# Scheduling of the transposes that feed the norms after a projection: PSUM bank order, the PE and Activation waits around it, and the progress semaphore

A Trainium2 kernel in raw Bass, reviewed for correctness before it was run.

## The reference

~~~python
import math
import jax, jax.numpy as jnp
from jax import lax
import numpy as np
D_MODEL = 1024
BATCH = 1
SEQ = 256
DEPTH = 4
N_MIXERS = 3
Q_BLOCK = 128
RMS_EPS = 1e-6
SB_HEADS = 16
SB_HEAD_DIM = D_MODEL // SB_HEADS
S5_GROUP = 16
S5_GROUPS = D_MODEL // S5_GROUP
S5_STATE = 64
S5_DT_MIN = 1e-3
S5_DT_MAX = 1e-1
MLA_HEADS = 16
MLA_NOPE = 64
MLA_ROPE = 32
MLA_V = 64
MLA_Q_RANK = 384
MLA_KV_RANK = 256
ROPE_THETA = 10000.0
D_FF = 2816
N_EXPERTS = 8
TOP_K = 2
D_FF_EXPERT = 1408
N_SB = (DEPTH + 2) // 3
N_S5 = (DEPTH + 1) // 3
N_MLA = DEPTH // 3
N_DENSE = (DEPTH + 1) // 2
N_MOE = DEPTH // 2
kernel_name = 'hybrid_stickbreak_s5_mla_moe_trunk'
def rms_norm(x, g):
    xf = x.astype(jnp.float32)
    y = xf * lax.rsqrt(jnp.mean(xf * xf, axis=-1, keepdims=True) + RMS_EPS)
    return (y * g.astype(jnp.float32)).astype(x.dtype)
def stick_breaking_attention(h, w_qkv, w_o):
    b, l, _ = h.shape
    qkv = (h @ w_qkv).reshape(b, l, 3, SB_HEADS, SB_HEAD_DIM)
    q, k, v = qkv[:, :, 0], qkv[:, :, 1], qkv[:, :, 2]
    scale = SB_HEAD_DIM ** -0.5
    outs = []
    for start in range(0, l, Q_BLOCK):
        end = start + Q_BLOCK
        z = jnp.einsum('bqhd,bkhd->bhqk', q[:, start:end], k[:, :end]).astype(jnp.float32) * scale
        strict = jnp.arange(end)[None, :] < jnp.arange(start, end)[:, None]
        log_one_minus = jnp.where(strict, jax.nn.log_sigmoid(-z), 0.0)
        tail = lax.cumsum(log_one_minus, axis=3, reverse=True) - log_one_minus
        weights = jnp.where(strict, jnp.exp(jax.nn.log_sigmoid(z) + tail), 0.0)
        outs.append(jnp.einsum('bhqk,bkhd->bqhd', weights.astype(v.dtype), v[:, :end]))
    o = jnp.concatenate(outs, axis=1).reshape(b, l, SB_HEADS * SB_HEAD_DIM)
    return o @ w_o
def _complex_affine_combine(prev, nxt):
    a1r, a1i, b1r, b1i = prev
    a2r, a2i, b2r, b2i = nxt
    ar = a2r * a1r - a2i * a1i
    ai = a2r * a1i + a2i * a1r
    br = a2r * b1r - a2i * b1i + b2r
    bi = a2r * b1i + a2i * b1r + b2i
    return (ar, ai, br, bi)
def s5_layer(h, lam_re, lam_im, log_dt, b_re, b_im, c_re, c_im, d_skip, w_glu):
    f32 = jnp.float32
    bsz, l, _ = h.shape
    lam_re = lam_re.astype(f32)
    lam_im = lam_im.astype(f32)
    dt = jnp.exp(log_dt.astype(f32))[:, None]
    mag = jnp.exp(lam_re * dt)
    ang = lam_im * dt
    a_re, a_im = mag * jnp.cos(ang), mag * jnp.sin(ang)
    den = lam_re * lam_re + lam_im * lam_im
    num_re = a_re - 1.0
    f_re = (num_re * lam_re + a_im * lam_im) / den
    f_im = (a_im * lam_re - num_re * lam_im) / den
    b_re = b_re.astype(f32)
    b_im = b_im.astype(f32)
    bb_re = f_re[..., None] * b_re - f_im[..., None] * b_im
    bb_im = f_re[..., None] * b_im + f_im[..., None] * b_re
    u = h.reshape(bsz, l, S5_GROUPS, S5_GROUP).astype(f32)
    bu_re = jnp.einsum('blgc,gpc->lbgp', u, bb_re)
    bu_im = jnp.einsum('blgc,gpc->lbgp', u, bb_im)
    a_re_t = jnp.broadcast_to(a_re, (l, 1) + a_re.shape)
    a_im_t = jnp.broadcast_to(a_im, (l, 1) + a_im.shape)
    _, _, x_re, x_im = lax.associative_scan(_complex_affine_combine, (a_re_t, a_im_t, bu_re, bu_im), axis=0)
    y = (jnp.einsum('lbgp,gcp->blgc', x_re, c_re.astype(f32))
         - jnp.einsum('lbgp,gcp->blgc', x_im, c_im.astype(f32)))
    y = y.reshape(bsz, l, D_MODEL) + d_skip.astype(f32) * h.astype(f32)
    y = jax.nn.gelu(y).astype(h.dtype)
    val, gate = jnp.split(y @ w_glu, 2, axis=-1)
    return val * jax.nn.sigmoid(gate)
def apply_rope(t, cos, sin):
    half = t.shape[-1] // 2
    t1 = t[..., :half].astype(jnp.float32)
    t2 = t[..., half:].astype(jnp.float32)
    return jnp.concatenate([t1 * cos - t2 * sin, t1 * sin + t2 * cos], axis=-1).astype(t.dtype)
def mla_attention(h, w_in, q_norm, w_q_b, kv_norm, w_kv_b, w_o, cos, sin):
    b, l, _ = h.shape
    c = h @ w_in
    q_c = c[..., :MLA_Q_RANK]
    kv_c = c[..., MLA_Q_RANK:MLA_Q_RANK + MLA_KV_RANK]
    k_rope = apply_rope(c[..., MLA_Q_RANK + MLA_KV_RANK:], cos, sin)
    q = (rms_norm(q_c, q_norm) @ w_q_b).reshape(b, l, MLA_HEADS, MLA_NOPE + MLA_ROPE)
    q_nope = q[..., :MLA_NOPE]
    q_rope = apply_rope(q[..., MLA_NOPE:], cos[:, None, :], sin[:, None, :])
    kv = (rms_norm(kv_c, kv_norm) @ w_kv_b).reshape(b, l, MLA_HEADS, MLA_NOPE + MLA_V)
    k_nope, v = kv[..., :MLA_NOPE], kv[..., MLA_NOPE:]
    scale = (MLA_NOPE + MLA_ROPE) ** -0.5
    outs = []
    for start in range(0, l, Q_BLOCK):
        end = start + Q_BLOCK
        s = (jnp.einsum('bqhd,bkhd->bhqk', q_nope[:, start:end], k_nope[:, :end])
             + jnp.einsum('bqhr,bkr->bhqk', q_rope[:, start:end], k_rope[:, :end])).astype(jnp.float32) * scale
        causal = jnp.arange(end)[None, :] <= jnp.arange(start, end)[:, None]
        p = jax.nn.softmax(jnp.where(causal, s, -jnp.inf), axis=-1)
        outs.append(jnp.einsum('bhqk,bkhv->bqhv', p.astype(v.dtype), v[:, :end]))
    o = jnp.concatenate(outs, axis=1).reshape(b, l, MLA_HEADS * MLA_V)
    return o @ w_o
def swiglu(h, w_gate_up, w_down):
    g, u = jnp.split(h @ w_gate_up, 2, axis=-1)
    return (jax.nn.silu(g) * u) @ w_down
def moe_swiglu(h, w_router, b_router, w_gate_up, w_down):
    b, l, d = h.shape
    hf = h.reshape(b * l, d)
    logits = (hf @ w_router).astype(jnp.float32) + b_router.astype(jnp.float32)
    top_v, top_i = lax.top_k(logits, TOP_K)
    top_w = jax.nn.softmax(top_v, axis=-1)
    gates = jnp.sum(jax.nn.one_hot(top_i, N_EXPERTS, dtype=jnp.float32) * top_w[..., None], axis=1)
    out = jnp.zeros((b * l, d), jnp.float32)
    for e in range(N_EXPERTS):
        out = out + gates[:, e:e + 1] * swiglu(hf, w_gate_up[e], w_down[e]).astype(jnp.float32)
    return out.astype(h.dtype).reshape(b, l, d)
def setup_inputs(seed: int = 0) -> dict:
    key = jax.random.key(seed)
    ks = iter(jax.random.split(key, 32))
    f32 = jnp.float32
    def nrm(shape, scale):
        return jax.random.normal(next(ks), shape, f32) * scale
    def gain(shape):
        return 1.0 + 0.05 * jax.random.normal(next(ks), shape, f32)
    state_idx = jnp.arange(S5_STATE, dtype=f32)
    return {
        'x': nrm((BATCH, SEQ, D_MODEL), 1.0),
        'norm_mix': gain((DEPTH, D_MODEL)),
        'norm_ffn': gain((DEPTH, D_MODEL)),
        'final_norm': gain((D_MODEL,)),
        'sb_w_qkv': nrm((N_SB, D_MODEL, 3 * D_MODEL), D_MODEL ** -0.5),
        'sb_w_o': nrm((N_SB, D_MODEL, D_MODEL), D_MODEL ** -0.5),
        's5_lambda_re': -0.5 + 0.01 * jax.random.normal(next(ks), (N_S5, S5_GROUPS, S5_STATE), f32),
        's5_lambda_im': math.pi * state_idx + 0.01 * jax.random.normal(next(ks), (N_S5, S5_GROUPS, S5_STATE), f32),
        's5_log_dt': jax.random.uniform(next(ks), (N_S5, S5_GROUPS), f32, math.log(S5_DT_MIN), math.log(S5_DT_MAX)),
        's5_b_re': nrm((N_S5, S5_GROUPS, S5_STATE, S5_GROUP), (2 * S5_GROUP) ** -0.5),
        's5_b_im': nrm((N_S5, S5_GROUPS, S5_STATE, S5_GROUP), (2 * S5_GROUP) ** -0.5),
        's5_c_re': nrm((N_S5, S5_GROUPS, S5_GROUP, S5_STATE), S5_STATE ** -0.5),
        's5_c_im': nrm((N_S5, S5_GROUPS, S5_GROUP, S5_STATE), S5_STATE ** -0.5),
        's5_d': nrm((N_S5, D_MODEL), 1.0),
        's5_w_glu': nrm((N_S5, D_MODEL, 2 * D_MODEL), D_MODEL ** -0.5),
        'mla_w_in': nrm((N_MLA, D_MODEL, MLA_Q_RANK + MLA_KV_RANK + MLA_ROPE), D_MODEL ** -0.5),
        'mla_q_norm': gain((N_MLA, MLA_Q_RANK)),
        'mla_w_q_b': nrm((N_MLA, MLA_Q_RANK, MLA_HEADS * (MLA_NOPE + MLA_ROPE)), MLA_Q_RANK ** -0.5),
        'mla_kv_norm': gain((N_MLA, MLA_KV_RANK)),
        'mla_w_kv_b': nrm((N_MLA, MLA_KV_RANK, MLA_HEADS * (MLA_NOPE + MLA_V)), MLA_KV_RANK ** -0.5),
        'mla_w_o': nrm((N_MLA, MLA_HEADS * MLA_V, D_MODEL), (MLA_HEADS * MLA_V) ** -0.5),
        'ffn_w_gate_up': nrm((N_DENSE, D_MODEL, 2 * D_FF), D_MODEL ** -0.5),
        'ffn_w_down': nrm((N_DENSE, D_FF, D_MODEL), D_FF ** -0.5),
        'moe_w_router': nrm((N_MOE, D_MODEL, N_EXPERTS), D_MODEL ** -0.5),
        'moe_b_router': nrm((N_MOE, N_EXPERTS), 0.01),
        'moe_w_gate_up': nrm((N_MOE, N_EXPERTS, D_MODEL, 2 * D_FF_EXPERT), D_MODEL ** -0.5),
        'moe_w_down': nrm((N_MOE, N_EXPERTS, D_FF_EXPERT, D_MODEL), D_FF_EXPERT ** -0.5),
    }
def reference(x, norm_mix, norm_ffn, final_norm, sb_w_qkv, sb_w_o,
              s5_lambda_re, s5_lambda_im, s5_log_dt, s5_b_re, s5_b_im, s5_c_re, s5_c_im, s5_d, s5_w_glu,
              mla_w_in, mla_q_norm, mla_w_q_b, mla_kv_norm, mla_w_kv_b, mla_w_o,
              ffn_w_gate_up, ffn_w_down, moe_w_router, moe_b_router, moe_w_gate_up, moe_w_down):
    l = x.shape[1]
    pos = jnp.arange(l, dtype=jnp.float32)
    inv_freq = ROPE_THETA ** (-jnp.arange(0, MLA_ROPE, 2, dtype=jnp.float32) / MLA_ROPE)
    ang = pos[:, None] * inv_freq[None, :]
    cos, sin = jnp.cos(ang), jnp.sin(ang)
    for i in range(DEPTH):
        h = rms_norm(x, norm_mix[i])
        kind, slot = i % N_MIXERS, i // N_MIXERS
        if kind == 0:
            m = stick_breaking_attention(h, sb_w_qkv[slot], sb_w_o[slot])
        elif kind == 1:
            m = s5_layer(h, s5_lambda_re[slot], s5_lambda_im[slot], s5_log_dt[slot], s5_b_re[slot], s5_b_im[slot],
                         s5_c_re[slot], s5_c_im[slot], s5_d[slot], s5_w_glu[slot])
        else:
            m = mla_attention(h, mla_w_in[slot], mla_q_norm[slot], mla_w_q_b[slot], mla_kv_norm[slot],
                              mla_w_kv_b[slot], mla_w_o[slot], cos, sin)
        x = x + m.astype(x.dtype)
        h = rms_norm(x, norm_ffn[i])
        if i % 2 == 0:
            f = swiglu(h, ffn_w_gate_up[i // 2], ffn_w_down[i // 2])
        else:
            f = moe_swiglu(h, moe_w_router[i // 2], moe_b_router[i // 2], moe_w_gate_up[i // 2], moe_w_down[i // 2])
        x = x + f.astype(x.dtype)
    return rms_norm(x, final_norm)
_drawn_inputs = setup_inputs
def setup_inputs(seed=0):
    import zlib
    import numpy as np
    out = dict(_drawn_inputs(seed))
    spreads = {}
    factors = {'s5_lambda_re': 8.0, 'mla_q_norm': 3.749}
    for name, (base, spread) in spreads.items():
        noise = np.random.default_rng([zlib.crc32(name.encode()), seed]).standard_normal(out[name].shape)
        drawn = base * np.exp(spread * noise) if base else spread * noise
        out[name] = __import__('jax').numpy.asarray(drawn.astype(out[name].dtype))
    for name, factor in factors.items():
        out[name] = (out[name] * factor).astype(out[name].dtype)
    return out
~~~

## The kernel before

This version failed with a data race:

~~~text
PsumBankConflict: PSUM bank conflict (core 0): Activation READ(PS) and the earlier PE WRITE(PS) both use PSUM bank 6, partitions 0-31, and nothing orders them: the earlier instruction is PE instruction #819 and engine Activation is only synchronized with PE instructions through #811. Two engines may not access one 2048-byte PSUM bank within the same 32-partition quadrant at the same time, reads included and whether or not their bytes overlap (here partitions 0-127 on PE and 0-127 on Activation): the bank is one single-ported RAM per partition and the hardware does not arbitrate. On trn2 the NEFF runs to completion and NRT reports TRAINIUM_NC_ERROR_TYPE_PSUM_COLLISION (NRT_EXEC_COMPLETED_WITH_ERR, code 1004), a colliding read can return corrupted data and a colliding Activation or DVE write is mostly dropped; measured for every pairing of a PE write, an Activation read or write and a DVE read or write in one block, clean across quadrants and across banks. Order the two with a semaphore wait, or put them on different banks. (neuron-cc's scheduler fences such pairs, in a pass concourse does not run; Tile serializes the accesses to each PSUM bank.)
Prior Instruction I-6286 :  PE Matmult out=[dt.float32@PS_set+3456:[[4096, 128], [1, 128]]] in=[dt.float32@cst_set:[[1092, 128], [1, 128]], dt.float32@x_set+1536:[[2048, 128], [1, 128]]] start_tensor_calc=True stop_tensor_calc=True is_transpose=True tile_size=(128, 128) tile_position=(0, 0)  update:S[nrm_tp]++1
[cut]
~~~

Parts that the change does not touch are left out, as marked.

~~~python
from contextlib import ExitStack
import numpy as np
import concourse.bass as bass
from concourse import mybir
F32 = mybir.dt.float32
F32R = mybir.dt.float32r
U32 = mybir.dt.uint32
I32 = mybir.dt.int32
ALU = mybir.AluOpType
ACT = mybir.ActivationFunctionType
AX = mybir.AxisListType
P = 128
D = 1024
L = 256
TT = L // P
KC = D // P
EPS = 1e-6
HEADS, HD = 16, 64
PAIRS = HEADS // 2
NOPE, ROPE, MV = 64, 32, 64
QR, KVR = 384, 256
QH = NOPE + ROPE
MLA_SCALE = float(QH) ** -0.5
ST = 32
SG, SS = 16, 64
FF, FE, NE = 2816, 1408, 8
W = 384
SLOT = KC * W
RAW, SPL = 4, 3
NEG = -1.0e30
CAP = P
C_ID, C_POW, C_TRI, C_ONE, C_CAUSAL, C_IOTA, C_LOWER, C_ONES, C_COS, C_SIN = (
    0, 128, 132, 260, 388, 516, 772, 900, 1028, 1060)
C_FIRST = 132
C_END = 1092
TWO_PI = 2.0 * np.pi
PI_A = 6.28125
PI_B = float(np.float32(np.round((TWO_PI - PI_A) * 2 ** 22) / 2 ** 22))
PI_C = float(TWO_PI - PI_A - PI_B)
PI_MAX = 3.1415925
# ... lines 41 to 83 left out
def weight_pieces():
# ... lines 85 to 89 left out
    def add_ffn(gu, down, ix, half):
        cols = widths(half)
        for kind, j in ffn_order(len(cols)):
            c0, cw = cols[j]
            if kind == "d":
# ... lines 95 to 97 left out
    def mark(name):
        base[name] = len(pieces)
    DCOLS = widths(D)
    def add_sb(a):
        mark(f"sb{a}")
        for i in range(3):
            add_cols("sb_w_qkv", (a,), D, [(i * D + c, w) for c, w in DCOLS])
        add_cols("sb_w_o", (a,), D, DCOLS)
    def add_dense(f):
        mark(f"dense{f}")
# ... lines 108 to 114 left out
    mark("s5")
    for c0, cw in DCOLS:
        add_cols("s5_w_glu", (0,), D, [(c0, cw), (D + c0, cw)])
    add_moe(0)
    mark("mla")
    add_cols("mla_w_in", (0,), D, [(0, QR), (QR, KVR + ROPE)])
    for half in range(2):
        add_cols("mla_w_q_b", (0,), QR, [(half * 768, 768)])
        add_cols("mla_w_kv_b", (0,), KVR, [(half * 1024, 1024)])
    add_cols("mla_w_o", (0,), D, DCOLS)
    add_dense(1)
    add_sb(1)
# ... lines 127 to 131 left out
def lay_out_weights(inputs):
    pieces, _ = weight_pieces()
    laid = np.zeros((len(pieces), P, SLOT), np.float32)
    for p0, (name, ix, r0, nr, c0, nc_) in enumerate(pieces):
        a = inputs[name][ix][r0:r0 + nr, c0:c0 + nc_]
        laid[p0, :, 0:nr // P * nc_] = a.reshape(nr // P, P, nc_).transpose(1, 0, 2).reshape(P, -1)
    return laid
def hybrid_trunk(nc, consts, gain_cols, w_all, x_in, norm_mix, norm_ffn, final_norm, lam_re_in, lam_im_in,
# ... lines 140 to 142 left out
    DCOLS = widths(D)
    GU_D, GU_E = widths(FF), widths(FE)
    MOE_PIECES = 3 * len(GU_E)
    assert MOE_PIECES % RAW == 0 and MOE_PIECES % SPL == 0
    NP = len(pieces)
    with ExitStack() as ctx:
        def sb(name, shape, dt=F32):
            return ctx.enter_context(nc.sbuf_tensor(name, shape, dt))
        sems = {}
        def sem(name):
            sems[name] = ctx.enter_context(nc.semaphore(name))
            return sems[name]
        PS = ctx.enter_context(nc.psum_tensor("PS", [P, 8, 512], F32))
# ... lines 156 to 176 left out
        def stage(*tensors):
            made = {}
            with ExitStack() as scope:
                for name, shape, dt in tensors:
                    made[name] = scope.enter_context(nc.sbuf_tensor(name, shape, dt))
            return made
        H = ("h", [P, TT, D], F32)
# ... lines 184 to 187 left out
        KB = 256
# ... lines 189 to 201 left out
                    ("sgl", [P, TT, W], F32), ("prod", [P, TT, W], F32),
                    ("pad_s5", [P, 3 * KB], F32),
                    ("decay", [P, 2, 4, L // 4], F32), ("kb", [P, 2, 4, P], F32), ("xx", [P, 2, 2, 4, L // 4], F32))
        s5g = s5m
        mo = stage(H, ("hh", [P, TT, D], F32R), ("hl", [P, TT, D], F32R),
                   ("gt", [P, D], F32), ("msg", [P, W], F32), ("mact", [P, W], F32),
                   ("mhi0", [P, W], F32R), ("mhi1", [P, W], F32R),
                   ("mlo0", [P, W], F32R), ("mlo1", [P, W], F32R),
                   ("pick", [P, TT, P], F32R), ("put", [P, TT, P], F32R),
                   ("yhi", [P, D], F32R), ("ylo", [P, D], F32R),
                   ("wr", [P, KC, NE], F32), ("wrh", [P, KC, NE], F32R), ("wrl", [P, KC, NE], F32R),
                   ("lg", [P, TT, NE], F32), ("top", [P, TT, NE], F32), ("topi", [P, TT, NE], U32),
                   ("topf", [P, TT, NE], F32), ("oh", [P, TT, 2, NE], F32), ("sel", [P, TT, NE], F32),
                   ("gw", [P, TT, 4], F32), ("route", [P, NE, 3, TT], F32), ("rb", [P, NE], F32), ("cmx", [P, 1], F32), ("lgt", [NE, L], F32),
                   ("cur", [P, 2, TT], F32), ("curg", [P, TT], F32), ("ysb", [P, D], F32),
                   ("rk", [P, TT, 2], F32), ("off", [P, TT, 2], F32), ("offi", [P, TT, 2], I32),
                   ("use", [P, TT, 2], F32), ("gy", [P, TT, 2], F32))
        h = mo["h"]
        fetched = stage(("pad_yg", [P, TT, D], F32), ("yg", [P, 2 * TT, D], F32))
        ov = stage(("pad_ov", [P, 8 * KB], F32), ("oT", [P, KC, P], F32), ("owg", [P, KC, P], F32),
                   ("owu", [P, KC, P], F32), ("owd", [P, D], F32), ("osilu", [P, P], F32), ("oact", [P, P], F32),
                   ("oy", [P, D], F32), ("opick", [P, TT, P], F32), ("oput", [P, TT, P], F32))
        ml = stage(("cn", [P, TT, QR + KVR + ROPE], F32), ("pad_ml", [P, 11 * KB - TT * (QR + KVR + ROPE)], F32),
                   ("mg", [P, QR + KVR], F32), ("pad_ml2", [P, 5 * KB - QR - KVR], F32),
                   ("kTm", [QH, HEADS, L], F32), ("vm", [P, TT, D], F32),
                   ("qt", [P, TT, HEADS // 2 * QH], F32), ("rt", [P, 4 * TT * HEADS // 2 * 16], F32),
                   ("pad_ml3", [P, 3 * KB], F32), ("st", [P, 12], F32), ("nm", [P, 4, 2], F32), ("mx", [P, 4, 2], F32),
                   ("sm", [P, HEADS, 2], F32), ("ri", [P, 2, 4], F32))
        mlb = stage(("qTm", [QH, HEADS, L], F32), ("pad_mlb", [P, 24 * KB], F32),
                    ("pb0", [P, 384], F32), ("pb1", [P, 384], F32), ("pb2", [P, 384], F32), ("pb3", [P, 384], F32),
                    ("pt0", [P, 384], F32), ("pt1", [P, 384], F32), ("ot", [P, 2, TT, 256], F32))
        ml.update({k: v for k, v in mlb.items()})
        tabs = nc.dram_tensor("s5_tables", [KC, P, SLOT], F32, kind="Internal").ap()
        y_mem = nc.dram_tensor("expert_rows", [(NE - 1) * P, D], F32, kind="Internal").ap()
        afd = nc.dram_tensor("s5_rows_af", [ST, 8, P], F32, kind="Internal").ap()
        raw_in = [sem(f"raw_in{i}") for i in range(RAW)]
        hi_done = sem("hi_done")
        lo_done = sem("lo_done")
        w_used = sem("w_used")
        x_in_s = [sem(f"x_in{t}") for t in range(TT)]
        cst_in, cst2_in, cols_in = sem("cst_in"), sem("cst2_in"), sem("cols_in")
        gain_in = sem("gain_in")
        x_up, x_most = sem("x_up"), sem("x_most")
        first_hi, first_lo = sem("first_hi"), sem("first_lo")
        rs_diag, rs_bc = sem("rs_diag"), sem("rs_bc")
        chain_v, chain_g = sem("chain_v"), sem("chain_g")
        nrm_sq, nrm_ms, nrm_rs, nrm_h = sem("nrm_sq"), sem("nrm_ms"), sem("nrm_rs"), sem("nrm_h")
        nrm_tp, nrm_hi, nrm_lo = sem("nrm_tp"), sem("nrm_hi"), sem("nrm_lo")
        out_s = sem("out_s")
        CHAIN_V = [0]
        def split3(pe, o, st, mv, start, stop):
            (sh, sl), (mh, mlw) = st, mv
            pe.matmul(o, sh, mlw, start=start, stop=False, skip_group_check=True)
            pe.matmul(o, sl, mh, start=False, stop=False, skip_group_check=True)
            return pe.matmul(o, sh, mh, start=False, stop=stop, skip_group_check=True)
        def wpiece(p, k, w):
            v = [q[p % SPL][:, 0:k * w].rearrange("p (k w) -> p k w", k=k) for q in (whi, wlo)]
            return v[0], v[1]
        def at(pair, *ix):
            return pair[0][ix], pair[1][ix]
        TAB0 = base["s5"] + RAW - 1
        assert KC % RAW == 0
        def table(c):
            return raw[(TAB0 + c) % RAW]
        def table_in(eng, c):
            eng.wait_ge(raw_in[(TAB0 + c) % RAW], 16 * ((TAB0 + c) // RAW + 1))
        def psize(p0):
            return pieces[p0][3] // P * pieces[p0][5]
        def load_piece(sp, p0, de=0):
            if TAB0 <= p0 < base["moe0"]:
                sp.wait_ge(s5_o, p0 + 1 - TAB0 + KC - RAW)
            elif p0 >= RAW:
                sp.wait_ge(lo_done, p0 - RAW + 1 + MOE_PIECES * de)
            n = psize(p0)
            src = w_all[p0] if type(de) is int else \
                w_all[bass.ds(p0 + MOE_PIECES * de, 1)].rearrange("a p n -> (a p) n")
            sp.dma_start(raw[p0 % RAW][:, 0:n], src[:, 0:n]).then_inc(raw_in[p0 % RAW], 16)
        def split_hi(act, p0, de=0):
            if p0 >= NP:
                return
            n = psize(p0)
            act.wait_ge(raw_in[p0 % RAW], 16 * (p0 // RAW + 1 + (KC // RAW if p0 >= TAB0 else 0))
                        + 16 * (MOE_PIECES // RAW) * de)
            if p0 >= SPL:
                act.wait_ge(w_used, p0 - SPL + 1 + MOE_PIECES * de)
# ... lines 287 to 294 left out
        FIRST = psize(0) // 2
# ... lines 296 to 327 left out
                    s5_taps_store(sp, 0)
                    s5_taps_load(sp, 1)
                    s5_powers_store(sp, 0)
                    s5_powers_load(sp, 1)
                for c in range(1, KC):
                    if p0 == base["dense0"] + (ND["d", c - 3] if c >= 3 else ND["g", c - 1]) + SPL + RAW:
                        s5_powers_store(sp, c)
                        if c + 1 < KC:
                            s5_powers_load(sp, c + 1)
                    if p0 == base["dense0"] + ND["u", c - 1] + SPL + RAW:
                        s5_taps_store(sp, c)
                        if c + 1 < KC:
                            s5_taps_load(sp, c + 1)
            s5_loads(sp)
            for p0 in range(base["s5"] + RAW - 1, base["moe0"]):
                load_piece(sp, p0)
            sp.wait_ge(s5_o, KC)
            moe_loads(sp, 0)
            for p0 in range(base["mla"], base["moe1"]):
                load_piece(sp, p0)
            moe_loads(sp, 1)
            for t in range(TT):
                sp.wait_ge(nrm_h, TT * WHOLE[8] + t + 1)
                sp.dma_start(out[0].rearrange("(t p) d -> t p d", p=P)[t], h[:, t, :]).then_inc(out_s, 16)
            sp.wait_ge(out_s, 16 * TT)
        def moe_loads(sp, m):
            b = base[f"moe{m}"]
            with sp.Fori(0, NE) as e:
                for s in range(MOE_PIECES):
                    load_piece(sp, b + s, e)
        def x_ready(eng, n, t):
            if n == 0:
                eng.wait_ge(x_in_s[t], 16)
            else:
                eng.wait_ge(x_up, TT * (n - 1) + t + 1)
        STAGES = ["sb0", "dense0", "s5", "moe0", "mla", "dense1", "sb1", "moe1"]
        def held_back(n, count):
            return range(base[STAGES[n]] + SPL - count, base[STAGES[n]] + SPL) if 1 <= n < 8 else ()
        WHOLE = {2: 0, 3: 1, 7: 2, 8: 3}
        TURNS = [8, 8, 4, 4, 8, 8, 8, 4]
        TP0 = [sum(TURNS[:n]) for n in range(8)]
        LO0 = [TP0[n] - (4 if n > 2 else 0) for n in range(8)]
        MOST = {1: 1, 2: 2, 5: 3, 6: 4, 7: 5}
        AFTER_PROJ = ((6, 0), (7, 0), (2, 0), (3, 0), (6, 1), (7, 1), (4, 0), (5, 0))
        CHUNK_AT = {0: ((0, 0), (1, 0), (2, 0), (3, 0), (7, 0), (4, 0), (5, 0), (6, 0)),
                    1: AFTER_PROJ, 5: AFTER_PROJ,
                    4: ((4, 0), (5, 0), (6, 0), (7, 0), (2, 0), (3, 0), (4, 1), (5, 1)),
                    6: ((0, 0), (1, 0), (2, 0), (3, 0), (0, 1), (1, 1), (2, 1), (3, 1))}
        def chunk(n, k):
            bank, half = CHUNK_AT[n][k]
            return PS[:, bank, half * L:half * L + L]
        def gain_of(n, k):
            return gain_t[:, n * KC + k:n * KC + k + 1]
        def turn_x(pe, n, ks):
            for k in ks:
                bank, half = CHUNK_AT[n][k]
                if half and n in (4, 6):
                    pe.wait_ge(nrm_lo, LO0[n] + CHUNK_AT[n].index((bank, 0)) + 1)
                for t in range(TT):
                    i = pe.transpose(PS[:, bank, half * L + t * P:half * L + (t + 1) * P],
                                     x[:, t, k * P:(k + 1) * P], ident)
                i.then_inc(nrm_tp, 1)
        def rows_sq(act, n):
            for t in range(TT):
                x_ready(act, n, t)
                act.activation(h[:, t, :], x[:, t, :], ACT.Square, accum_out=stat[:, 0, t:t + 1])\
                    .then_inc(nrm_sq, 1)
        def norm_act(act, n):
            if n not in WHOLE:
                if n == 0:
                    act.wait_ge(cols_in, 16)
                for k in range(KC):
                    act.wait_ge(nrm_tp, TP0[n] + k + 1)
                    if k == 0 and n in (1, 5):
                        act.wait_ge(w_used, base[STAGES[n]])
                    if n in (1, 5) and CHUNK_AT[n][k][1]:
                        act.wait_ge(nrm_lo, LO0[n] + k - 4 + 1)
                    act.activation(hT_hi[:, k, :], chunk(n, k), ACT.Copy, scale=gain_of(n, k)).then_inc(nrm_hi, 1)
                if n == 0:
                    split_first_hi(act)
                if n == 6:
                    split_hi(act, base["sb1"] + 1)
                rows_sq(act, n)
                for p0 in held_back(n, 1):
                    split_hi(act, p0)
                return
            rows_sq(act, n)
            for p0 in held_back(n, 2 if n == 2 else 1):
                split_hi(act, p0)
            if n == 8:
                return
            if n in (3, 7):
                act.wait_ge(m_wr, 32 * (n // 4 + 1))
                act.activation(mo["wrh"][:], mo["wr"][:], ACT.Copy).then_inc(m_hi, 1)
            for j in range(4):
                act.wait_ge(nrm_tp, TP0[n] + j + 1)
                if n == 2:
                    act.activation(s5m["hTf"][:, 2 * j:2 * j + 2, :].rearrange("p k l -> p (k l)"), PS[:, j, :],
                                   ACT.Copy).then_inc(nrm_hi, 1)
                else:
                    act.activation(hT_hi[:, 2 * j:2 * j + 2, :].rearrange("p k l -> p (k l)"), PS[:, j, :],
                                   ACT.Copy).then_inc(nrm_hi, 1)
        def mean_sq(dve, n):
            for t in range(TT):
                dve.wait_ge(nrm_sq, TT * n + t + 1)
                dve.tensor_scalar(stat[:, 1, t:t + 1], stat[:, 0, t:t + 1], 1.0 / D, EPS, ALU.mult, ALU.add)\
                    .then_inc(nrm_ms, 1)
        def norm_dve(dve, n):
            if n not in WHOLE:
                for k in range(KC):
                    dve.wait_ge(nrm_hi, TP0[n] + k + 1)
                    dve.scalar_tensor_tensor(out=hT_lo[:, k, :], in0=chunk(n, k), scalar=gain_of(n, k),
                                             in1=hT_hi[:, k, :].bitcast(F32), op0=ALU.mult, op1=ALU.subtract)\
                        .then_inc(nrm_lo, 1)
                if n == 0:
                    split_first_lo(dve)
                mean_sq(dve, n)
                if n in (0, 6):
                    for t in range(TT):
# ... lines 447 to 463 left out
            for j in range(4 if n not in (2, 8) else 0):
                dve.wait_ge(nrm_hi, TP0[n] + j + 1)
                v = slice(2 * j, 2 * j + 2)
                dve.tensor_tensor(hT_lo[:, v, :].rearrange("p k l -> p (k l)"), PS[:, j, :],
                                  hT_hi[:, v, :].rearrange("p k l -> p (k l)").bitcast(F32), ALU.subtract)\
                    .then_inc(nrm_lo, 1)
            if n not in (3, 7):
                for p0 in held_back(n, 2):
# ... lines 472 to 490 left out
        WARM_BANK = (None, 7, 0, 4, 0, 7, 0, 7, None)
        def norm_pe(pe, n):
            if n == 0:
                pe.wait_ge(cst_in, 16)
                for t in range(TT):
                    pe.wait_ge(x_in_s[t], 16)
                    for k in range(KC):
                        bank = CHUNK_AT[0][k][0]
                        i = pe.transpose(PS[:, bank, t * P:(t + 1) * P], x[:, t, k * P:(k + 1) * P], ident)
                        if t == TT - 1:
                            i.then_inc(nrm_tp, 1)
                return
            if n == 4:
                keep_warm(pe, WARM_BANK[n], 4)
                for t in range(TT):
                    x_ready(pe, n, t)
                turn_x(pe, n, range(KC))
                return
            if n == 3:
                pe.wait_ge(s5_pr, 2)
            keep_warm(pe, WARM_BANK[n], 4)
            for t in range(TT):
                pe.wait_ge(nrm_h, TT * WHOLE[n] + t + 1)
                for k in range(KC):
                    o = (k % 2) * L + t * P
                    i = pe.transpose(PS[:, k // 2, o:o + P], h[:, t, k * P:(k + 1) * P], ident)
                    if t == TT - 1 and k % 2:
                        i.then_inc(nrm_tp, 1)
            keep_warm(pe, 7, 2)
        def hT_ready(pe, n, k=KC - 1):
            pe.wait_ge(nrm_lo, LO0[n] + (k // 2 if n in WHOLE else k) + 1)
        def late_turns(pe, n):
            for t in range(TT):
                x_ready(pe, n, t)
            turn_x(pe, n, range(KC))
        def proj_pe(pe, b0, ready, n):
            for i, (c0, w) in enumerate(DCOLS):
                p = b0 + i
                piece_ready(pe, p)
                wp = wpiece(p, KC, w)
                for t in range(TT):
                    for k in range(KC):
                        if i == 0 and t == 0:
                            ready(k)
                        last = split3(pe, PS[:, 2 * i + t, 0:w], at((hT_hi, hT_lo), slice(None), k, slice(t * P, (t + 1) * P)),
                                      at(wp, slice(None), k, slice(None)), k == 0, k == KC - 1)
                last.then_inc(w_used, 1)
        def proj_dve(dve, b0, between=None):
            for i, (c0, w) in enumerate(DCOLS):
                dve.wait_ge(w_used, b0 + i + 1)
                for t in range(TT):
                    ins = dve.tensor_tensor(x[:, t, c0:c0 + w], x[:, t, c0:c0 + w], PS[:, 2 * i + t, 0:w], ALU.add)
                    if i == len(DCOLS) - 1:
                        ins.then_inc(x_up, 1)
                    elif i == len(DCOLS) - 2 and t == TT - 1:
                        ins.then_inc(x_most, 1)
                if i < len(DCOLS) - 2:
                    split_lo(dve, b0 + i + SPL)
                    if between:
                        between()
        def proj_act(act, b0):
            for i in range(len(DCOLS) - 1):
                split_hi(act, b0 + i + SPL)
        at_q, at_k, at_va, at_vd = sem("at_q"), sem("at_k"), sem("at_va"), sem("at_vd")
        at_z, at_self, at_l, at_sp, at_m = (sem("at_z"), sem("at_self"), sem("at_l"),
                                                sem("at_sp"), sem("at_m"))
        at_c, at_w, at_wm, at_pv, at_oh, at_ol = (sem("at_c"), sem("at_w"), sem("at_wm"), sem("at_pv"),
                                                  sem("at_oh"), sem("at_ol"))
        NB = D // P
        QT, KT, VV = att["qT"], att["kT"], att["vv"]
        AZ, SP_, PW = [att["az0"], att["az1"]], [att["sp0"], att["sp1"]], [att["pw0"], att["pw1"]]
        QKB = ((4, 5, 6), (7, 2, 3))
        QKW = [w // P for _, w in DCOLS]
        def qk_bank(n, c):
            return PS[:, QKB[n % 2][c], 0:L]
        def zpair(i):
            return PS[:, 2 * (i % 3):2 * (i % 3) + 2, 0:384]
        RS_DIAG, RS_ROW = att["az0"][:, :, 0:P], gain[:, 0:L]
        def first_columns(pe, p, norm):
            wp = wpiece(p, KC, W)
            def part(c, ks):
                for k in ks:
                    last = split3(pe, qk_bank(0, c), at(wp, slice(None), k, slice(c * P, (c + 1) * P)),
                                  at((hT_hi, hT_lo), slice(None), k, slice(None)), k == 0, k == KC - 1)
                return last
            if norm == 0:
                hT_ready(pe, norm)
                pe.wait_ge(first_lo, 1)
                for c in range(QKW[0]):
                    part(c, range(4))
                piece_ready(pe, p)
            else:
                piece_ready(pe, p)
                hT_ready(pe, norm, 3)
                part(0, range(4))
                x_ready(pe, norm, 0)
                part(1, range(4))
                late_turns(pe, norm)
# ... lines 589 to 602 left out
        def sb_pe(pe, a, n):
            b0 = base[f"sb{a}"]
            norm = n
            for s in range(2):
                for i, (c0, w) in enumerate(DCOLS):
                    p = b0 + 3 * s + i
                    wp = wpiece(p, KC, w)
# ... lines 610 to 614 left out
                    if n in (2, 3, 4):
                        pe.wait_ge(at_q, NB * a + sum(QKW[:n - 1]))
                    elif n == 5:
                        pe.wait_ge(at_k, NB * a + QKW[0])
                    for c in range(w // P):
# ... lines 620 to 622 left out
                    last.then_inc(w_used, 1)
            for i, (c0, w) in enumerate(DCOLS):
                p = b0 + 6 + i
                piece_ready(pe, p)
# ... lines 627 to 691 left out
        def sb_act(act, a, n):
            b0 = base[f"sb{a}"]
            for i, (c0, w) in enumerate(DCOLS):
                split_hi(act, b0 + i + SPL)
            for i in range(3):
                split_hi(act, b0 + 3 + i + SPL)
            act.wait_ge(nrm_rs, TT * (n + 1))
            for i, (c0, w) in enumerate(DCOLS):
                act.wait_ge(w_used, b0 + 6 + i + 1)
                split_hi(act, b0 + 6 + i + SPL)
# ... lines 702 to 726 left out
        def sb_dve(dve, a, n):
            b0 = base[f"sb{a}"]
            def link(ins):
                CHAIN_V[0] += 1
                ins.then_inc(chain_v, 1)
                dve.wait_ge(chain_v, CHAIN_V[0])
            dve.wait_ge(rs_bc, a + 1)
            link(dve.tensor_copy(RS_ROW, PS[:, 0, 0:L]))
            for i, (c0, w) in enumerate(DCOLS):
                dve.wait_ge(w_used, b0 + i + 1)
                for c in range(w // P):
# ... lines 738 to 740 left out
                split_lo(dve, b0 + i + SPL)
            for i, (c0, w) in enumerate(DCOLS):
                dve.wait_ge(w_used, b0 + 3 + i + 1)
                for c in range(w // P):
                    b = c0 // P + c
                    dve.tensor_tensor(KT[:, b, :], qk_bank(3 + i, c), RS_ROW, ALU.mult).then_inc(at_k, 1)
                split_lo(dve, b0 + 3 + i + SPL)
            for i, (c0, w) in enumerate(DCOLS):
                dve.wait_ge(w_used, b0 + 6 + i + 1)
                dve.tensor_scalar(VV[:, 1, c0:c0 + w], PS[:, (2 * i + 1) % 4, 0:w], stat[:, 2, 1:2], None, ALU.mult)\
# ... lines 751 to 787 left out
        JD = len(GU_D)
        AHI, ALO = [ff["ahi0"], ff["ahi1"]], [ff["alo0"], ff["alo1"]]
        def numbered(n):
            return {key: s for s, key in enumerate(ffn_order(n))}
        ND, NX = numbered(JD), numbered(len(GU_E))
        def turn_at(j):
            return (4 if j == 1 else 2) * 512
        def dense_pe(pe, f, n):
# ... lines 796 to 830 left out
            for j in range(JD + 2):
# ... lines 832 to 842 left out
                if j == JD + 1:
                    last_downs()
                elif 2 <= j < JD:
                    i = j - 2
                    p, kc = b0 + ND["d", i], GU_D[i][1] // P
# ... lines 848 to 881 left out
                if 2 <= j < JD:
                    split_hi(act, b0 + ND["d", j - 2] + SPL)
                if j < JD:
                    split_hi(act, b0 + ND["u", j] + SPL)
        def dense_dve(dve, f, n):
            b0 = base[f"dense{f}"]
            for j in range(JD + 2):
                if 1 <= j <= JD:
                    m = GU_D[j - 1][1] // P * L
                    if j < JD:
                        split_lo(dve, b0 + ND["g", j] + SPL)
                    dve.wait_ge(f_hi, JD * f + j)
                    dve.tensor_tensor(ALO[(j - 1) % 2][:, 0:m], psf[:, turn_at(j):turn_at(j) + m],
                                      AHI[(j - 1) % 2][:, 0:m].bitcast(F32), ALU.subtract).then_inc(f_lo, 1)
                elif j == 0:
                    split_lo(dve, b0 + ND["g", j] + SPL)
                if 2 <= j < JD:
                    split_lo(dve, b0 + ND["d", j - 2] + SPL)
                if j < JD:
                    if f == 0 and j + 1 < KC:
                        s5_powers_dve(dve, j + 1)
                    p, w = b0 + ND["u", j], GU_D[j][1]
                    dve.wait_ge(w_used, p + 1)
                    dve.wait_ge(f_silu, JD * f + j + 1)
                    for t in range(TT):
                        i = dve.scalar_tensor_tensor(out=ff["act"][:, t, 0:w], in0=PS[:, 2 + t, 0:w],
                                                     scalar=stat[:, 2, t:t + 1], in1=ff["sg"][:, t, 0:w],
                                                     op0=ALU.mult, op1=ALU.mult)
                    i.then_inc(f_mul, 1)
                    split_lo(dve, p + SPL)
                    if f == 0 and j + 1 < KC:
                        s5_taps_dve(dve, j + 1)
            for half in range(2):
                c = slice(half * 512, half * 512 + 512)
                for t in range(TT):
                    if (half, t) == (1, TT - 1):
                        dve.wait_ge(w_used, b0 + 3 * JD)
                    else:
                        dve.wait_ge(f_down, 3 * f + 2 * half + t + 1)
                    i = dve.tensor_tensor(x[:, t, c], x[:, t, c], PS[:, 4 + 2 * t + half, :], ALU.add)
                    if half == 1:
                        i.then_inc(x_up, 1)
                    elif t == TT - 1:
                        i.then_inc(x_most, 1)
        s5_ld, s5_a, s5_g, s5_rows, s5_parT, s5_parE = (sem("s5_ld"), sem("s5_a"), sem("s5_g"), sem("s5_rows"),
                                                        sem("s5_parT"), sem("s5_parE"))
        s5_rd, s5_af, s5_bs = sem("s5_rd"), sem("s5_af"), [sem("s5_bs0"), sem("s5_bs1")]
        s5_pa, s5_gp, s5_gd, s5_dec = sem("s5_pa"), sem("s5_gp"), sem("s5_gd"), sem("s5_dec")
        s5_gw, s5_ww, s5_cn = sem("s5_gw"), sem("s5_ww"), sem("s5_cn")
        s5_tw = [sem("s5_tw0"), sem("s5_tw1")]
        s5_in, s5_m, s5_x, s5_o, s5_y1, s5_k, s5_ke, s5_dd = (
            sem("s5_in"), sem("s5_m"), sem("s5_x"), sem("s5_o"), sem("s5_y1"), sem("s5_k"), sem("s5_ke"), sem("s5_dd"))
        s5_cv, s5_ac, s5_ge, s5_yh, s5_yl, s5_sg, s5_pr = (
            sem("s5_cv"), sem("s5_ac"), sem("s5_ge"), sem("s5_yh"), sem("s5_yl"), sem("s5_sg"), sem("s5_pr"))
        T_G, T_W, T_B, T_R = slice(0, 1280), slice(1280, 2304), slice(2304, 2560), slice(2560, 3072)
        def tab_g(c):
            return table(c)[:, T_G].rearrange("p (r q i o) -> p r q i o", r=4, q=2, i=5)
        def tab_b(c):
            return table(c)[:, T_B].rearrange("p (r q o) -> p r q o", r=4, q=2)
        def tab_w(c):
            return table(c)[:, T_W].rearrange("p (n q s) -> p n q s", n=4, q=2)
        def tab_r(c):
            return table(c)[:, T_R].rearrange("p (a l) -> p a l", a=2)
        R = setup["r_w"]
        r_dtb = setup["r_dt"][:].rearrange("t (g a) -> t g a", a=1).to_broadcast([ST, 2, SS])
        def row(i):
            return R[:, i, :]
        def row2(i):
            return R[:, i, :].rearrange("t (g p) -> t g p", g=2)
        LRDT, ANG, KK, RED, TMP, ABS, A_RE, A_IM, DEN, MAG, CO, SI, F_RE, F_IM = range(14)
        RG = [0]
        def glink(pool, ins):
            RG[0] += 1
            ins.then_inc(chain_g, 1)
            pool.wait_ge(chain_g, RG[0])
        def s5_setup_pool(pool):
            pool.dma_start(setup["r_lr"][:], lam_re_in[0].rearrange("(t g) p -> t (g p)", g=2)).then_inc(s5_ld, 16)
            pool.dma_start(setup["r_li"][:], lam_im_in[0].rearrange("(t g) p -> t (g p)", g=2)).then_inc(s5_ld, 16)
            pool.dma_start(setup["r_ldt"][:], log_dt_in[0].rearrange("(t g) -> t g", g=2)).then_inc(s5_ld, 16)
        def s5_setup_pool2(pool):
            lr, li = setup["r_lr"], setup["r_li"]
            g2 = lambda t: t[:].rearrange("t (g p) -> t g p", g=2)
            pool.wait_ge(cst_in, 16)
            pool.wait_ge(s5_a, 1)
            glink(pool, pool.tensor_tensor(row2(LRDT), g2(lr), r_dtb, ALU.mult))
            glink(pool, pool.tensor_tensor(row2(ANG), g2(li), r_dtb, ALU.mult))
# ... lines 968 to 1027 left out
        def s5_turns_dve(dve, part):
# ... lines 1029 to 1032 left out
            k = [CHAIN_V[0]]
            def link(ins):
                k[0] += 1
                ins.then_inc(chain_v, 1)
                dve.wait_ge(chain_v, k[0])
            def power(n, q):
# ... lines 1039 to 1045 left out
            if part == 0:
# ... lines 1047 to 1057 left out
                link(dve.tensor_tensor(power(3, 1), a_, b_, ALU.add))
            elif part == 1:
                square(co, si, wc, ws)
                square(wc, ws, wc, ws)
# ... lines 1062 to 1084 left out
        def s5_tables_pool(pool):
# ... lines 1086 to 1101 left out
            for c in range(KC):
# ... lines 1103 to 1109 left out
                A = lambda t: t[:, four, :].rearrange("p t (o u) -> p t o u", o=1).to_broadcast(shape)
                B = lambda t: t[:, four, :].rearrange("p t (v o) -> p t v o", o=1).to_broadcast(shape)
# ... lines 1112 to 1140 left out
        def s5_powers_dve(dve, c):
            k = [CHAIN_V[0]]
            def link(ins):
                k[0] += 1
                ins.then_inc(chain_v, 1)
                dve.wait_ge(chain_v, k[0])
            o, pa = ff["g_out"][:, T_G].rearrange("p (r q i o) -> p r q i o", r=4, q=2, i=5), ff["t_pow"]
# ... lines 1148 to 1167 left out
        def s5_taps_dve(dve, c):
            k = [CHAIN_V[0]]
            def link(ins):
                k[0] += 1
                ins.then_inc(chain_v, 1)
                dve.wait_ge(chain_v, k[0])
            o = ff["g_out"][:, T_W].rearrange("p (n q s) -> p n q s", n=4, q=2)
# ... lines 1175 to 1188 left out
        def s5_pe(pe):
# ... lines 1190 to 1254 left out
            b0 = base["s5"]
            for i, (c0, w) in enumerate(DCOLS):
                for q in range(2):
                    p = b0 + 2 * i + q
# ... lines 1259 to 1270 left out
        def s5_act(act):
# ... lines 1272 to 1301 left out
            b0 = base["s5"]
            for i, (c0, w) in enumerate(DCOLS):
                split_hi(act, b0 + 2 * i + SPL)
                act.wait_ge(w_used, b0 + 2 * i + 2)
# ... lines 1306 to 1308 left out
                act.activation(s5g["sgl"][:, :, 0:w], PS[:, g:g + 2, 0:w], ACT.Sigmoid).then_inc(s5_sg, 1)
                if i < len(DCOLS) - 1:
                    split_hi(act, b0 + 2 * i + 1 + SPL)
        def s5_dve(dve):
            vk = [CHAIN_V[0]]
            def mark(ins):
                vk[0] += 1
                ins.then_inc(chain_v, 1)
                return vk[0]
            def low(k):
# ... lines 1319 to 1353 left out
            for k in range(KC - 3, KC):
                low(k)
            def link(ins):
                dve.wait_ge(chain_v, mark(ins))
            b0 = base["s5"]
            for i, (c0, w) in enumerate(DCOLS):
                if i < len(DCOLS) - 1:
                    split_lo(dve, b0 + 2 * i + SPL)
                dve.wait_ge(s5_sg, i + 1)
# ... lines 1363 to 1366 left out
                for t in range(TT):
                    ins = dve.tensor_tensor(x[:, t, c0:c0 + w], x[:, t, c0:c0 + w], s5g["prod"][:, t, 0:w], ALU.add)
                    if i == len(DCOLS) - 1:
                        ins.then_inc(x_up, 1)
                if i < len(DCOLS) - 1:
                    link(ins)
                    split_lo(dve, b0 + 2 * i + 1 + SPL)
            CHAIN_V[0] = vk[0]
# ... lines 1375 to 1433 left out
        JE = len(GU_E)
        MHI, MLO = [mo["mhi0"], mo["mhi1"]], [mo["mlo0"], mo["mlo1"]]
        IOTA = cst[:, C_IOTA:C_IOTA + P]
        YG = fetched["yg"]
# ... lines 1438 to 1630 left out
        def moe_dve(dve, m, n):
            mk = [CHAIN_V[0]]
            def link(ins):
                mk[0] += 1
                ins.then_inc(chain_v, 1)
                dve.wait_ge(chain_v, mk[0])
            for t in range(TT):
# ... lines 1638 to 1786 left out
            for t in range(TT):
                dve.sem_inc(x_up, 1)
        def moe_pool(pool, m, n):
            for t in range(TT):
# ... lines 1791 to 1807 left out
        HB = FE // P
# ... lines 1809 to 1819 left out
        SCB = (1, 3, 6, 7)
# ... lines 1821 to 1916 left out
        CN = QR + KVR
        HG = HEADS // 2
# ... lines 1919 to 2056 left out
        def mla_act(act):
# ... lines 2058 to 2089 left out
            for i in range(HEADS + 5):
                if i < HEADS:
# ... lines 2092 to 2095 left out
                    for t, (c, w) in enumerate(((0, P), (P, L))):
                        ins = act.activation(pb[:, c:c + w], PS[:, i % 3, c:c + w], ACT.Exp,
                                             bias=ml["nm"][:, i % 4, t:t + 1], scale=MLA_SCALE,
                                             accum_out=ml["sm"][:, i, t:t + 1])
                    ins.then_inc(l_p, 1)
                if i >= 8 and i % 4 == 0:
                    out_hi(act, i // 4 - 2)
# ... lines 2103 to 2107 left out
        def mla_dve(dve):
            b0 = base["mla"]
            st = ml["st"]
            k = [CHAIN_V[0]]
            def link(ins):
                k[0] += 1
                ins.then_inc(chain_v, 1)
                dve.wait_ge(chain_v, k[0])
            dve.wait_ge(nrm_rs, TT * 5)
# ... lines 2117 to 2306 left out
_INS = ["x", "norm_mix", "norm_ffn", "final_norm", "s5_lambda_re", "s5_lambda_im", "s5_log_dt",
        "s5_bc", "s5_skip", "mla_q_norm", "mla_kv_norm", "moe_w_router", "moe_b_router",
        "moe_w_gate_up", "moe_w_down"]
def kernel(**inputs):
# ... lines 2311 to 2318 left out
    args = [nc.dram_tensor(name, a.shape, F32, kind="ExternalInput").ap() for name, a in arrays.items()]
    for name in _INS:
        a = np.ascontiguousarray(inputs[name])
        arrays[f"in_{name}"] = a
        args.append(nc.dram_tensor(f"in_{name}", a.shape, mybir.dt.from_np(a.dtype), kind="ExternalInput").ap())
    args.append(nc.dram_tensor("out_0", [1, L, D], F32, kind="ExternalOutput").ap())
# ... lines 2325 to 2328 left out
~~~

## The change

The transposes of `x` for norms 1 and 5 now use six banks once before any bank takes a second half. PE itself holds back each second-half transpose until the DVE has finished with the first half of that bank, as norms 4 and 6 already did. The Activation engine then needs only `nrm_tp` before it reads a chunk, so its extra waits go. The `x_most` semaphore and the `MOST` table, which served turns made before `x` was complete, are removed.

~~~diff
--- before.py
+++ after.py
@@ -240,9 +240,9 @@
         w_used = sem("w_used")
         x_in_s = [sem(f"x_in{t}") for t in range(TT)]
         cst_in, cst2_in, cols_in = sem("cst_in"), sem("cst2_in"), sem("cols_in")
         gain_in = sem("gain_in")
-        x_up, x_most = sem("x_up"), sem("x_most")
+        x_up = sem("x_up")
         first_hi, first_lo = sem("first_hi"), sem("first_lo")
         rs_diag, rs_bc = sem("rs_diag"), sem("rs_bc")
         chain_v, chain_g = sem("chain_v"), sem("chain_g")
         nrm_sq, nrm_ms, nrm_rs, nrm_h = sem("nrm_sq"), sem("nrm_ms"), sem("nrm_rs"), sem("nrm_h")
@@ -366,10 +366,9 @@
         WHOLE = {2: 0, 3: 1, 7: 2, 8: 3}
         TURNS = [8, 8, 4, 4, 8, 8, 8, 4]
         TP0 = [sum(TURNS[:n]) for n in range(8)]
         LO0 = [TP0[n] - (4 if n > 2 else 0) for n in range(8)]
-        MOST = {1: 1, 2: 2, 5: 3, 6: 4, 7: 5}
-        AFTER_PROJ = ((6, 0), (7, 0), (2, 0), (3, 0), (6, 1), (7, 1), (4, 0), (5, 0))
+        AFTER_PROJ = ((6, 0), (7, 0), (2, 0), (3, 0), (4, 0), (5, 0), (6, 1), (7, 1))
         CHUNK_AT = {0: ((0, 0), (1, 0), (2, 0), (3, 0), (7, 0), (4, 0), (5, 0), (6, 0)),
                     1: AFTER_PROJ, 5: AFTER_PROJ,
                     4: ((4, 0), (5, 0), (6, 0), (7, 0), (2, 0), (3, 0), (4, 1), (5, 1)),
                     6: ((0, 0), (1, 0), (2, 0), (3, 0), (0, 1), (1, 1), (2, 1), (3, 1))}
@@ -380,9 +379,9 @@
             return gain_t[:, n * KC + k:n * KC + k + 1]
         def turn_x(pe, n, ks):
             for k in ks:
                 bank, half = CHUNK_AT[n][k]
-                if half and n in (4, 6):
+                if half:
                     pe.wait_ge(nrm_lo, LO0[n] + CHUNK_AT[n].index((bank, 0)) + 1)
                 for t in range(TT):
                     i = pe.transpose(PS[:, bank, half * L + t * P:half * L + (t + 1) * P],
                                      x[:, t, k * P:(k + 1) * P], ident)
@@ -397,12 +396,8 @@
                 if n == 0:
                     act.wait_ge(cols_in, 16)
                 for k in range(KC):
                     act.wait_ge(nrm_tp, TP0[n] + k + 1)
-                    if k == 0 and n in (1, 5):
-                        act.wait_ge(w_used, base[STAGES[n]])
-                    if n in (1, 5) and CHUNK_AT[n][k][1]:
-                        act.wait_ge(nrm_lo, LO0[n] + k - 4 + 1)
                     act.activation(hT_hi[:, k, :], chunk(n, k), ACT.Copy, scale=gain_of(n, k)).then_inc(nrm_hi, 1)
                 if n == 0:
                     split_first_hi(act)
                 if n == 6:
@@ -541,10 +536,8 @@
                 for t in range(TT):
                     ins = dve.tensor_tensor(x[:, t, c0:c0 + w], x[:, t, c0:c0 + w], PS[:, 2 * i + t, 0:w], ALU.add)
                     if i == len(DCOLS) - 1:
                         ins.then_inc(x_up, 1)
-                    elif i == len(DCOLS) - 2 and t == TT - 1:
-                        ins.then_inc(x_most, 1)
                 if i < len(DCOLS) - 2:
                     split_lo(dve, b0 + i + SPL)
                     if between:
                         between()
@@ -920,10 +913,8 @@
                         dve.wait_ge(f_down, 3 * f + 2 * half + t + 1)
                     i = dve.tensor_tensor(x[:, t, c], x[:, t, c], PS[:, 4 + 2 * t + half, :], ALU.add)
                     if half == 1:
                         i.then_inc(x_up, 1)
-                    elif t == TT - 1:
-                        i.then_inc(x_most, 1)
         s5_ld, s5_a, s5_g, s5_rows, s5_parT, s5_parE = (sem("s5_ld"), sem("s5_a"), sem("s5_g"), sem("s5_rows"),
                                                         sem("s5_parT"), sem("s5_parE"))
         s5_rd, s5_af, s5_bs = sem("s5_rd"), sem("s5_af"), [sem("s5_bs0"), sem("s5_bs1")]
         s5_pa, s5_gp, s5_gd, s5_dec = sem("s5_pa"), sem("s5_gp"), sem("s5_gd"), sem("s5_dec")
~~~

## The check

The check is the build for the chip, then a run in the instruction-level simulator with its race detector on. The run must end, and the outputs must be finite and agree with the reference within bounds. The ways it can end:

A. it passes
B. a data race: two accesses to the same memory (SBUF, PSUM or DRAM) that nothing orders, a PSUM bank conflict among them
C. a semaphore race: a wait that different increments can meet, or an increment or clear that is not ordered with a wait and can change what the wait sees
D. deadlock or hang: instructions wait on each other for ever, whether the build finds the cycle, the simulator stops, or the run times out
E. NaN or inf turns up in an output or on the way
F. wrong values: finite, but they differ from the reference by more than the check allows
G. a read of memory that was never written or still holds another tile's data, or an access out of bounds
H. the build refuses the kernel: no space, an operand or instruction that the hardware rules do not allow, or a check of the builder such as low-precision accumulation
I. the chip stops the program with an error

## The review, before the run

**Norm 1, the reported conflict.** The old order wrote chunk 4 into bank 6 while Activation read chunk 0 there. In the new `AFTER_PROJ`, chunks 0 to 5 lie in banks 6, 7, 2, 3, 4, 5, and chunks 6 and 7 in the second halves of 6 and 7.
- `TP0` is 0, 8, 16, 20, 24, 32, 40, 48. `LO0` is 0, 8, 16, 16, 20, 28, 36, 44.
- For chunk 6, PE waits `nrm_lo >= 8 + 0 + 1`, the DVE's subtraction for chunk 0. That instruction itself waited on `nrm_hi`, so both readers of bank 6 are done. Chunk 7 waits for 10, the same for bank 7.
- Activation reads chunk 6 only after `nrm_tp` 15, and by then PE has finished with bank 6. The conflict is closed.

**Banks 2 to 5 after the projection.** `proj_dve` reads `PS[:, 2 * i + t, 0:w]`. `late_turns` waits for `x_up` of both `t`, so every such read is complete. Safe.

**Removed Activation waits.** `nrm_tp` comes from PE after the projection, so it covers `w_used >= base[...]`. The wait on `nrm_lo` has moved to PE. Safe.

**Circular wait in norms 1 and 5.** Chunks 0 to 5 need nothing from PE beyond `nrm_tp`, so `nrm_lo` 9 and 10 arrive. Norm 5 is the same with `LO0` 28. The count of `nrm_lo` is 8, 16, 16, 20, 28, 36 after norms 0 to 5, and it agrees with the table.

**Semaphore hygiene.** In the code shown, only the DVE increments `nrm_lo` and only PE increments `nrm_tp`. No shown line still uses `x_most` or `MOST`.

**Numerics and layout.** Only the bank of a chunk changes, and every reader goes through `chunk(n, k)`. Values are unaffected.

**Norm 6, the least trusted place.** No shown path turns chunks early any more: `proj_pe` has no turns, nothing shown waits on `x_most`, and `late_turns` runs `turn_x(pe, n, range(KC))`, all eight chunks. In `first_columns`, the branch for a norm other than 0 still runs in the order of the early scheme:
- `hT_ready(pe, norm, 3)`
- `part(0, range(4))`
- `x_ready(pe, norm, 0)`
- `part(1, range(4))`
- `late_turns(pe, norm)`

With `norm` = 6, `hT_ready` waits for `nrm_lo >= 36 + 3 + 1 = 40`. After norm 5 the count is 36. The next increment is the DVE's chunk 0, which waits `nrm_hi >= 41`. Activation gives that only after `nrm_tp >= 41`. The count of `nrm_tp` after norms 0 to 5 is 40, and the turn that makes it 41 is in `late_turns`, behind the wait in PE's own program. PE, Activation and DVE would wait on each other for ever.

The left-out lines could rescue this only by turning chunks 0 to 3 earlier, for instance in `last_downs`. That does not fit either. `late_turns` would turn the same four again, giving 12 increments where `TURNS[6]` is 8. Activation's wait of 45 for chunk 4 would be met by the repeated chunk 0. It would then read the second half of bank 0 with nothing ordering it against PE's write there: a bank conflict.

Such a turn would also need a signal that columns 0 to 511 of `x` are ready, and `x_most` was that signal. `norm_pe` cannot serve norm 6 either, because its last path indexes `WHOLE[n]`, which has no 6.

The earlier version stopped at norm 1, so its run says nothing about norm 6. The change does not touch `first_columns`.

**Left open.** A `keep_warm` on bank 7 in the hidden part of `dense_pe`, if there is one, would collide if it followed `late_turns`. The reported transposes run without a break, from #810 to #819 by count.

Chances: A 0.12, B 0.13, C 0.02, D 0.66, E 0.01, F 0.02, G 0.02, H 0.02, I 0.00.

Forecast: D

## The result

The version deadlocked.

~~~text
DeadlockException: Deadlock detected!
simulate(): machine quiescent with 72 timeline(s) still parked — deadlock:
  core 0 I-11760: parked on DeviceAcquire { device: Engine { engine: PE, component: WAIT_STAGE }, role: OTHER, parts: DeviceParts { mask: 65535, mode: 0 } }
  core 0 I-11760: parked on SemWait { wait: SyncWait { sync_type: semaphore, id: 126, ant_name: Some("nrm_lo"), wait_mode: sem_ge_imm, wait_value: Some(40), wait_reg: None }, receive_overhead_ns: 29 }
  core 0 I-11761: parked on DeviceAcquire { device: Engine { engine: PE, component: WAIT_STAGE }, role: OTHER, parts: DeviceParts { mask: 65535, mode: 0 } }
  core 0 I-11762: parked on DeviceAcquire { device: Engine { engine: PE, component: WAIT_STAGE }, role: OTHER, parts: DeviceParts { mask: 65535, mode: 0 } }
  core 0 I-11763: parked on DeviceAcquire { device: Engine { engine: PE, component: WAIT_STAGE }, role: OTHER, parts: DeviceParts { mask: 65535, mode: 0 } }
  core 0 I-11764: parked on DeviceAcquire { device: Engine { engine: PE, component: WAIT_STAGE }, role: OTHER, parts: DeviceParts { mask: 65535, mode: 0 } }
  core 0 I-11765: parked on DeviceAcquire { device: Engine { engine: PE, component: WAIT_STAGE }, role: OTHER, parts: DeviceParts { mask: 65535, mode: 0 } }
  core 0 I-11766: parked on DeviceAcquire { device: Engine { engine: PE, component: WAIT_STAGE }, role: OTHER, parts: DeviceParts { mask: 65535, mode: 0 } }
  core 0 I-11767: parked on DeviceAcquire { device: Engine { engine: PE, component: WAIT_STAGE }, role: OTHER, parts: DeviceParts { mask: 65535, mode: 0 } }
  core 0 I-11778:
~~~

## The repair

A later version passed the same check. Against the failing version:

~~~diff
--- before.py
+++ after.py
@@ -568,24 +568,22 @@
                 return last
             if norm == 0:
                 hT_ready(pe, norm)
                 pe.wait_ge(first_lo, 1)
                 for c in range(QKW[0]):
                     part(c, range(4))
                 piece_ready(pe, p)
             else:
                 piece_ready(pe, p)
+                late_turns(pe, norm)
                 hT_ready(pe, norm, 3)
-                part(0, range(4))
-                x_ready(pe, norm, 0)
-                part(1, range(4))
-                late_turns(pe, norm)
-                part(2, range(4))
+                for c in range(QKW[0]):
+                    part(c, range(4))
             for c in range(QKW[0]):
                 for k in range(4, KC):
                     if c == 0:
                         hT_ready(pe, norm, k)
                     last = part(c, (k,))
             last.then_inc(w_used, 1)
             if norm == 0:
                 pe.wait_ge(cst2_in, 16)
             for t in range(TT):
~~~

## Why

**The fault.** In `first_columns`, the branch for a norm other than 0 puts a wait ahead of the work that lets the wait be met. In PE program order it reads:

- `piece_ready(pe, p)`
- `hT_ready(pe, norm, 3)`
- `part(0, range(4))`
- `x_ready(pe, norm, 0)`
- `part(1, range(4))`
- `late_turns(pe, norm)`

The waiter is `hT_ready(pe, norm, 3)`. The turns it depends on are in `late_turns(pe, norm)`, which stands later in the same in-order PE program.

**The arithmetic, for norm 6.** `TURNS = [8, 8, 4, 4, 8, 8, 8, 4]` gives `TP0[6]` = 40 and `LO0[6]` = 40 - 4 = 36. Norm 6 is not in `WHOLE`, so `hT_ready(pe, norm, 3)` waits for `nrm_lo` >= 36 + 3 + 1 = 40. The tool reports this number: I-11760 on PE waits on `nrm_lo` with `wait_value: Some(40)`.

After norm 5, `nrm_lo` stands at 36. Three engines then depend on each other:

- DVE raises it to 37 only after `dve.wait_ge(nrm_hi, TP0[n] + k + 1)`, that is `nrm_hi` >= 41.
- Activation gives that only after `act.wait_ge(nrm_tp, TP0[n] + k + 1)`, that is `nrm_tp` >= 41.
- `nrm_tp` is 40 after norms 0 to 5. The transposes that raise it are in `late_turns`, which PE cannot reach.

One other wait in the code shown has the value 40: `turn_x` asks for 36 + 3 + 1 before chunk 7 of norm 6. The repaired version keeps `turn_x` and passes, so that wait can be met. The stuck one is therefore the one in `first_columns`.

**Relation to the change.** The change does not touch `first_columns`. The earlier version stopped at a bank conflict on bank 6, and this run gets past it. No line that runs can still wait on `x_most`, because the new version builds without that name. That the earlier version would have stopped at the same wait follows from its code but was not run.

**The repair.** The line that cures the fault is `late_turns(pe, norm)` moved above `hT_ready(pe, norm, 3)`. All eight turns are now issued first. Chunks 0 to 3 use the first halves of banks 0 to 3 and need only `x_ready`, so `nrm_tp` reaches 44 and `nrm_lo` can rise to 40. Chunks 4 to 7 wait for `nrm_lo` 37, 38, 39 and 40, which chunks 0 to 3 supply. This removes the circular dependency itself; no wait on data is weakened.

The rest is tidying. `x_ready(pe, norm, 0)` became redundant, since `late_turns` waits for both `t`. The three `part` calls became a loop over `QKW[0]`, which covers the same columns if `QKW[0]` is 3. The one-line move alone was not run.

**Not settled.** The printed log ends before any row that can be tied to Activation or DVE. Their parked waits on 41 come from the code. The line that calls `first_columns` for norm 6 is left out above; the value 40 and the repair identify it.

## On a chip

Yes: the wait could not be met on a chip either, so the kernel would hang until the execute timeout. This rests on the code, where an in-order PE program waits for its own later instructions, and on the Trainium skill's page "Debugging Trainium Hangs", which lists an unsatisfiable set of semaphore waits as a cause of a hang.

## The review in hindsight

The review chose D and named the exact wait. The deciding step was to follow the change past the norms it edits, to another norm that uses the same scheme. There it compared program order with numbers: "`hT_ready` waits for `nrm_lo >= 36 + 3 + 1 = 40`", against a turn 41 that is "behind the wait in PE's own program". The tool printed the same semaphore and the same 40.

It also closed the escape by way of left-out early turns, by counting 12 increments against a `TURNS[6]` of 8. It noted rightly that the earlier run stopped at norm 1 and so said nothing about norm 6.

One point could have been firmer. It wrote only that "nothing shown waits on `x_most`". The diff deletes the semaphore and removes no wait on it. So a left-out wait would have broken the build, and no wait on it can remain in a version that runs. That makes early turns guarded by it less likely still. The forecast was not affected.

## What to carry to other kernels

When work is moved from an early place to a later one in an engine's program, check every wait between the two places. A wait there that needs increments which come only from the moved work, directly or through other engines, can never be met. Put numbers on it: the semaphore's value on arrival, the value waited for, and the program position of the instruction that starts the chain. A run that stopped at an earlier fault clears nothing after it, so trace the later stages that share the scheme even when the diff leaves them alone.
